# Re-spreading the adaLN modulation dot products over the first feed-forward pass and the mix phase

A Trainium2 kernel in Tile, reviewed for correctness before it was run.

## The reference

~~~python
import jax, jax.numpy as jnp
from jax import lax
import numpy as np
D_MODEL = 1024
BATCH = 1
SEQ = 512
DEPTH = 2
HEAD_DIM = 64
MIX_WIDTH = D_MODEL
ATT_Q_HEADS = (MIX_WIDTH // 2) // HEAD_DIM
ATT_KV_HEADS = 2
ATT_GROUP = ATT_Q_HEADS // ATT_KV_HEADS
ATT_WIDTH = ATT_Q_HEADS * HEAD_DIM
ATT_KV_WIDTH = ATT_KV_HEADS * HEAD_DIM
WINDOW = 128
BLOCK = 128
RWKV_HEADS = (MIX_WIDTH // 4) // HEAD_DIM
RWKV_WIDTH = RWKV_HEADS * HEAD_DIM
DECAY_LORA = 64
ICLR_LORA = 64
GATE_LORA = 128
RWKV_GN_EPS = 64e-5
CONV_WIDTH = MIX_WIDTH - ATT_WIDTH - RWKV_WIDTH
CONV_K = 3
ATT_PROJ_WIDTH = ATT_WIDTH + 2 * ATT_KV_WIDTH
RWKV_SIZES = (RWKV_WIDTH, RWKV_WIDTH, RWKV_WIDTH, DECAY_LORA, ICLR_LORA, GATE_LORA)
RWKV_PROJ_WIDTH = 3 * RWKV_WIDTH + DECAY_LORA + ICLR_LORA + GATE_LORA
CONV_PROJ_WIDTH = 3 * CONV_WIDTH
PROJ_WIDTH = ATT_PROJ_WIDTH + RWKV_PROJ_WIDTH + CONV_PROJ_WIDTH
D_FF = 2816
N_MOD = 9
EPS = 1e-6
kernel_name = "hymba_style_hybrid_swa_rwkv7_shortconv_macaron_adaln"
def rms_norm(x, gain):
    xf = x.astype(jnp.float32)
    y = xf * lax.rsqrt(jnp.mean(xf * xf, axis=-1, keepdims=True) + EPS)
    return (y * gain.astype(jnp.float32)).astype(x.dtype)
def swiglu(x, w_in, w_out):
    gate, up = jnp.split(x @ w_in, 2, axis=-1)
    return (jax.nn.silu(gate) * up) @ w_out
def token_shift(p):
    return jnp.pad(p, ((0, 0), (1, 0), (0, 0)))[:, :-1]
def sliding_window_sink_attention(qkv, q_gain, k_gain, sinks):
    B, T, _ = qkv.shape
    nb = T // BLOCK
    q, k, v = jnp.split(qkv, [ATT_WIDTH, ATT_WIDTH + ATT_KV_WIDTH], axis=-1)
    q = rms_norm(q.reshape(B, T, ATT_Q_HEADS, HEAD_DIM), q_gain)
    k = rms_norm(k.reshape(B, T, ATT_KV_HEADS, HEAD_DIM), k_gain)
    v = v.reshape(B, T, ATT_KV_HEADS, HEAD_DIM)
    qb = q.reshape(B, nb, BLOCK, ATT_KV_HEADS, ATT_GROUP, HEAD_DIM)
    def band(z):
        zb = z.reshape(B, nb, BLOCK, ATT_KV_HEADS, HEAD_DIM)
        prev = jnp.pad(zb, ((0, 0), (1, 0), (0, 0), (0, 0), (0, 0)))[:, :-1]
        return jnp.concatenate([prev, zb], axis=2)
    kb, vb = band(k), band(v)
    scores = jnp.einsum('bnqhgd,bnkhd->bnhgqk', qb, kb).astype(jnp.float32) * (HEAD_DIM ** -0.5)
    blk = jnp.arange(nb)[:, None, None] * BLOCK
    q_pos = blk + jnp.arange(BLOCK)[None, :, None]
    k_pos = blk - BLOCK + jnp.arange(2 * BLOCK)[None, None, :]
    diff = q_pos - k_pos
    mask = (k_pos >= 0) & (diff >= 0) & (diff < WINDOW)
    scores = jnp.where(mask[None, :, None, None], scores, -jnp.inf)
    sink = sinks.astype(jnp.float32).reshape(ATT_KV_HEADS, ATT_GROUP)[None, None, :, :, None, None]
    sink = jnp.broadcast_to(sink, scores.shape[:-1] + (1,))
    probs = jax.nn.softmax(jnp.concatenate([scores, sink], axis=-1), axis=-1)[..., :-1]
    out = jnp.einsum('bnhgqk,bnkhd->bnqhgd', probs.astype(v.dtype), vb)
    return out.reshape(B, T, ATT_WIDTH)
def rwkv7_time_mix(p, mu, w0, w_w2, a0, w_a2, w_g2, k_k, k_a, r_k, gn_w, gn_b):
    B, T, _ = p.shape
    f32 = jnp.float32
    p = p + mu * (token_shift(p) - p)
    r, k, v, wd, ad, gd = jnp.split(p, np.cumsum(RWKV_SIZES)[:-1].tolist(), axis=-1)
    r, k, v = r.astype(f32), k.astype(f32), v.astype(f32)
    w_log = -jax.nn.softplus(-(w0 + jnp.tanh(wd) @ w_w2).astype(f32)) - 0.5
    decay = jnp.exp(-jnp.exp(w_log))
    a = jax.nn.sigmoid((a0 + ad @ w_a2).astype(f32))
    g = (jax.nn.sigmoid(gd) @ w_g2).astype(f32)
    kk = (k * k_k).reshape(B, T, RWKV_HEADS, HEAD_DIM)
    kk = kk / jnp.maximum(jnp.linalg.norm(kk, axis=-1, keepdims=True), 1e-12)
    k = k * (1.0 + (a - 1.0) * k_a)
    hs = lambda z: z.reshape(B, T, RWKV_HEADS, HEAD_DIM)
    r, k, v, a, decay = hs(r), hs(k), hs(v), hs(a), hs(decay)
    def step(S, inp):
        r_t, w_t, k_t, v_t, kk_t, a_t = inp
        s_kk = jnp.einsum('bhvk,bhk->bhv', S, kk_t)
        S = (S * w_t[:, :, None, :] - s_kk[..., None] * (kk_t * a_t)[:, :, None, :]
             + v_t[..., None] * k_t[:, :, None, :])
        return S, jnp.einsum('bhvk,bhk->bhv', S, r_t)
    xs = tuple(jnp.swapaxes(z, 0, 1) for z in (r, decay, k, v, kk, a))
    S0 = jnp.zeros((B, RWKV_HEADS, HEAD_DIM, HEAD_DIM), f32)
    _, y = lax.scan(step, S0, xs)
    y = jnp.swapaxes(y, 0, 1)
    mean = jnp.mean(y, axis=-1, keepdims=True)
    var = jnp.mean(jnp.square(y - mean), axis=-1, keepdims=True)
    y = ((y - mean) * lax.rsqrt(var + RWKV_GN_EPS)).reshape(B, T, RWKV_WIDTH) * gn_w + gn_b
    bonus = jnp.sum(r * k * r_k, axis=-1, keepdims=True) * v
    y = (y + bonus.reshape(B, T, RWKV_WIDTH)) * g
    return y.astype(p.dtype)
def short_conv_mix(p, conv_w):
    b_gate, c_gate, h = jnp.split(p, [CONV_WIDTH, 2 * CONV_WIDTH], axis=-1)
    u = c_gate * h
    y = lax.conv_general_dilated(u, conv_w[:, None, :].astype(u.dtype), window_strides=(1,),
                                 padding=[(CONV_K - 1, 0)], dimension_numbers=('NWC', 'WIO', 'NWC'),
                                 feature_group_count=CONV_WIDTH)
    return b_gate * y
def setup_inputs(seed: int = 0) -> dict:
    key = jax.random.key(seed)
    ks = iter(jax.random.split(key, 32))
    nrm = lambda shape, s: jax.random.normal(next(ks), shape, jnp.float32) * s
    L, D = DEPTH, D_MODEL
    return {
        'x': nrm((BATCH, SEQ, D), 1.0),
        'c': nrm((BATCH, D), 1.0),
        'w_ada': nrm((L, D, N_MOD * D), 0.1 * D ** -0.5),
        'b_ada': nrm((L, N_MOD * D), 0.01),
        'g_ffn1': 1.0 + nrm((L, D), 0.05),
        'w_ffn1_in': nrm((L, D, 2 * D_FF), D ** -0.5),
        'w_ffn1_out': nrm((L, D_FF, D), D_FF ** -0.5),
        'g_mix': 1.0 + nrm((L, D), 0.05),
        'w_mix_in': nrm((L, D, PROJ_WIDTH), D ** -0.5),
        'w_mix_out': nrm((L, MIX_WIDTH, D), MIX_WIDTH ** -0.5),
        'att_q_gain': 1.0 + nrm((L, HEAD_DIM), 0.05),
        'att_k_gain': 1.0 + nrm((L, HEAD_DIM), 0.05),
        'att_sinks': nrm((L, ATT_Q_HEADS), 1.0),
        'rwkv_mu': jax.random.uniform(next(ks), (L, RWKV_PROJ_WIDTH), jnp.float32),
        'rwkv_w0': jax.random.uniform(next(ks), (L, RWKV_WIDTH), jnp.float32, -6.0, -1.0),
        'rwkv_w_w2': nrm((L, DECAY_LORA, RWKV_WIDTH), 0.1 * DECAY_LORA ** -0.5),
        'rwkv_a0': nrm((L, RWKV_WIDTH), 0.1),
        'rwkv_a_w2': nrm((L, ICLR_LORA, RWKV_WIDTH), 0.1 * ICLR_LORA ** -0.5),
        'rwkv_g_w2': nrm((L, GATE_LORA, RWKV_WIDTH), GATE_LORA ** -0.5),
        'rwkv_k_k': 1.0 + nrm((L, RWKV_WIDTH), 0.1),
        'rwkv_k_a': 1.0 + nrm((L, RWKV_WIDTH), 0.1),
        'rwkv_r_k': nrm((L, RWKV_HEADS, HEAD_DIM), 0.1),
        'rwkv_gn_w': 1.0 + nrm((L, RWKV_WIDTH), 0.05),
        'rwkv_gn_b': nrm((L, RWKV_WIDTH), 0.01),
        'conv_w': nrm((L, CONV_K, CONV_WIDTH), CONV_K ** -0.5),
        'g_ffn2': 1.0 + nrm((L, D), 0.05),
        'w_ffn2_in': nrm((L, D, 2 * D_FF), D ** -0.5),
        'w_ffn2_out': nrm((L, D_FF, D), D_FF ** -0.5),
    }
def reference(x, c, w_ada, b_ada, g_ffn1, w_ffn1_in, w_ffn1_out, g_mix, w_mix_in, w_mix_out,
              att_q_gain, att_k_gain, att_sinks, rwkv_mu, rwkv_w0, rwkv_w_w2, rwkv_a0, rwkv_a_w2,
              rwkv_g_w2, rwkv_k_k, rwkv_k_a, rwkv_r_k, rwkv_gn_w, rwkv_gn_b, conv_w,
              g_ffn2, w_ffn2_in, w_ffn2_out):
    h = x
    B = x.shape[0]
    c_act = jax.nn.silu(c)
    for l in range(DEPTH):
        mod = (c_act @ w_ada[l] + b_ada[l]).reshape(B, N_MOD, D_MODEL)
        sh1, sc1, gt1, sh2, sc2, gt2, sh3, sc3, gt3 = [mod[:, i, None, :] for i in range(N_MOD)]
        hn = rms_norm(h, g_ffn1[l]) * (1.0 + sc1) + sh1
        h = h + 0.5 * (1.0 + gt1) * swiglu(hn, w_ffn1_in[l], w_ffn1_out[l])
        hn = rms_norm(h, g_mix[l]) * (1.0 + sc2) + sh2
        proj = hn @ w_mix_in[l]
        p_att, p_rwkv, p_conv = jnp.split(proj, [ATT_PROJ_WIDTH, ATT_PROJ_WIDTH + RWKV_PROJ_WIDTH], axis=-1)
        y_att = sliding_window_sink_attention(p_att, att_q_gain[l], att_k_gain[l], att_sinks[l])
        y_rwkv = rwkv7_time_mix(p_rwkv, rwkv_mu[l], rwkv_w0[l], rwkv_w_w2[l], rwkv_a0[l], rwkv_a_w2[l],
                                rwkv_g_w2[l], rwkv_k_k[l], rwkv_k_a[l], rwkv_r_k[l], rwkv_gn_w[l], rwkv_gn_b[l])
        y_conv = short_conv_mix(p_conv, conv_w[l])
        mixed = jnp.concatenate([y_att, y_rwkv, y_conv], axis=-1) @ w_mix_out[l]
        h = h + (1.0 + gt2) * mixed
        hn = rms_norm(h, g_ffn2[l]) * (1.0 + sc3) + sh3
        h = h + 0.5 * (1.0 + gt3) * swiglu(hn, w_ffn2_in[l], w_ffn2_out[l])
    return h
_drawn_inputs = setup_inputs
def setup_inputs(seed=0):
    import zlib
    import numpy as np
    out = dict(_drawn_inputs(seed))
    spreads = {}
    factors = {'att_q_gain': 6.777,
     'att_k_gain': 7.327,
     'att_sinks': 12.419,
     'rwkv_w_w2': 8.0,
     'rwkv_a0': 3.526,
     'rwkv_a_w2': 3.645,
     'rwkv_gn_w': 3.338,
     'rwkv_gn_b': 8.0}
    for name, (base, spread) in spreads.items():
        noise = np.random.default_rng([zlib.crc32(name.encode()), seed]).standard_normal(out[name].shape)
        drawn = base * np.exp(spread * noise) if base else spread * noise
        out[name] = __import__('jax').numpy.asarray(drawn.astype(out[name].dtype))
    for name, factor in factors.items():
        out[name] = (out[name] * factor).astype(out[name].dtype)
    return out
~~~

## The kernel before

This version passed the check below.

Parts that the change does not touch are left out, as marked.

~~~python
import math
from contextlib import ExitStack, contextmanager, nullcontext
import concourse.bass as bass
import concourse.tile as tile
from concourse import mybir
from concourse._compat import with_exitstack
F32 = mybir.dt.float32
F32R = mybir.dt.float32r
I32 = mybir.dt.int32
AF = mybir.ActivationFunctionType
ALU = mybir.AluOpType
AXL = mybir.AxisListType
ORDER = mybir.DependencyInfo(mybir.DependencyClass.Sync, mybir.DependencyReason.DATA)
P = 128
D = 1024
T = 512
L = 2
KD = D // P
FF = 2816
NF = FF // P
EPS = 1e-6
GN_EPS = 64e-5
NB = T // P
CH = 64
NC = T // CH
HB = math.exp(-0.5) / 2
BASE = 16
QE = False
TILES = ("key", "value", "q0", "q1", "q2", "q3", "lo", "k0", "r0", "v0", "c0", "u0", "o0", "k1", "r1", "v1", "gate", "c1", "u1", "o1")
STEPS = ("c0","w1","S00","x0","w1","C00","x1","c1","w1",4,"q0","q1",4,"q2","q3","D01","x2","x3","T0",4,"q4","q5","D02","x4","x5",4,"q6","q7",2,"T1",2,"u","D03","v","x6","x7","D11",2,"r","S10",1,"a0","a1","C10",1,"n0","n1","a2","l0","a3","l1","n2","n3",2,"S12","a4","l2","a5","l3",2,"C12","S13","n4","n5","a6","l4","a7","l5",2,"C13","n6","n7",1,"l6","l7",1)
PAD = 26
GAP = 448
GROUPS = ((0, 12), (12, 22))
DOTS = {
    (0, 0): {1: (0, 1, 2, 3, 4, 5, 6, 7), 2: (0, 1, 2, 3, 0), 4: (0, 1, 2, 3), 5: (4, 5, 6, 7), 6: (4, 5, 6, 7), 7: (4, 5, 6, 7), 8: (5, 6, 7), 9: (6, 7), 10: (7,)},
    (0, 6): {2: (0, 1, 2, 3), 3: (4, 5, 6, 7), 4: (2, 3, 4, 5), 5: (6, 7, 2, 3), 6: (5, 6, 7, 4), 7: (5, 6, 7, 4), 8: (5, 6, 7), 9: (6, 7), 10: (7,)},
    (1, 6): {2: (0, 1), 3: (4, 5), 4: (2, 3), 5: (6,)},
}
DOTS[1, 0] = DOTS[0, 6]
MIX_DOTS = ("q1", "q2", "q3", "q3", "q3", "sum", "sum", "root", "root", "lo", "lo", "k0", "r0")
RWKV_WORK, ATT_WORK, FILL_WORK = 29.8, 15.2, 129.6
def _columns(spec):
    cols, n = {}, 0
    for name, w in spec:
        cols[name] = (n, n + w)
        n += w
    return cols, n
PAR, NPAR = _columns((
    ("b_ada", 72), ("g1", 8), ("gm", 8), ("g2", 8), ("qg", 1), ("kg", 1), ("sinks", 8),
    ("mu", 8), ("w0", 2), ("a0", 2), ("kk", 2), ("ka", 2), ("rk", 2), ("gnw", 2), ("gnb", 2),
    ("cw", 6),
))
CON, NCON = _columns((
    ("ident", P), ("bones", P), ("su", CH), ("iu", CH), ("diag", CH),
    ("lev0", CH), ("lev1", CH), ("i64", CH), ("mc", P), ("mp", P), ("mq", P),
))
@with_exitstack
def trunk_kernel(ctx, tc, ins, out, layers=L, phases=("ffn1", "mix", "ffn2")):
    nc = tc.nc
    PSUM = bass.MemoryType.PSUM
    const = ctx.enter_context(tc.tile_pool(name="const", bufs=1))
    small_ = ctx.enter_context(tc.tile_pool(name="small", bufs=2))
    hp_ = ctx.enter_context(tc.tile_pool(name="hres", bufs=1))
    wp = ctx.enter_context(tc.tile_pool(name="wp", bufs=3))
    hn0 = ctx.enter_context(tc.tile_pool(name="hn0", bufs=2))
    hnp = ctx.enter_context(tc.tile_pool(name="hnp", bufs=2 * KD - 2))
    hnp.tile([P, GAP // 4], F32, name="gap", tag="gap", bufs=1)
    sp = ctx.enter_context(tc.tile_pool(name="sp", bufs=2))
    ps = ctx.enter_context(tc.tile_pool(name="ps", bufs=4, space=PSUM))
    dram = ctx.enter_context(tc.tile_pool(name="dram", bufs=1, space=bass.MemoryType.DRAM))
    tt, stt, ts = nc.vector.tensor_tensor, nc.vector.scalar_tensor_tensor, nc.vector.tensor_scalar
    act, mm = nc.scalar.activation, nc.tensor.matmul
    def E(name="e", dt=F32):
        return sp.tile([P, T], dt, name=name, tag="e", bufs=4)
    BANKS = ("mm", "r0", "r1", "x")
    turn = [0]
    def psum(shape, name, tag="x"):
        return ps.tile(shape, F32, name=name, tag=tag, bufs=2)
    def psmm(tags=("mm",)):
        turn[0] += 1
        return psum([P, T], "ps_mm", tags[turn[0] % len(tags)])
    def mm3(acc, w, k, x, sl, start, stop):
        wH, wL, xH, xL = w[0][:, k], w[1][:, k], x[0][:, sl], x[1][:, sl]
        mm(acc, wH, xH, start=start, stop=False)
        mm(acc, wH, xL, start=False, stop=False)
        mm(acc, wL, xH, start=False, stop=stop)
    def mm6(acc, w, k, x, start, stop):
        for n, (a, b) in enumerate(((0, 0), (0, 1), (1, 0))):
            for sl in HALVES:
                mm(acc[:, sl], w[a][:, k], x[b][:, sl], start=start and n == 0 and sl is HALVES[0], stop=stop and n == 2, skip_group_check=True)
    def split(hi, lo, src):
        nc.scalar.copy(hi, src)
        return nc.vector.tensor_sub(lo, src, hi.bitcast(F32))
    def rows_of(k, names):
        pool = hnp if k else hn0
        return tuple(pool.tile([P, T], F32R, name=n, tag="hn") for n in names)
    ALL = slice(0, T)
    HALVES = (slice(0, T // 2), slice(T // 2, T))
    rows = (slice(0, CH), slice(CH, P))
    cT = const.tile([P, KD], F32, name="cT")
    nc.sync.dma_start(cT, ins["cT"])
    con = const.tile([P, NCON], F32, name="con")
    nc.sync.dma_start(con[:, :P], ins["con"][:, :P])
    h = [hp_.tile([P, T], F32, name=f"h{i}") for i in range(KD)]
    par = const.tile([P, L, NPAR], F32, name="par")
    nc.sync.dma_start(par, ins["par"])
    const.tile([P, PAD], F32, name="pad")
    cact = const.tile([P, KD], F32, name="cact")
    act(cact, cT, AF.Silu)
    ones_f = sp.tile([P, P], F32, name="ones_f", tag="e", bufs=4)
    nc.vector.memset(ones_f, 1.0)
    ones_r = const.tile([P, P], F32R, name="ones_r")
    nc.scalar.copy(ones_r, ones_f)
    ones = ones_r.bitcast(F32)
    zero = const.tile([P, CH], F32, name="zero")
    nc.vector.memset(zero, 0.0)
    part = const.tile([P, 1], F32, name="part")
    nc.vector.memset(part, 1.0 / 32)
    vals = {}
    for name, v in (("eps", EPS), ("eps64", 64 * EPS), ("gneps", GN_EPS), ("nhb", -HB)):
        t = const.tile([P, 1], F32, name=f"v_{name}")
# ... lines 122 to 140 left out
    def ada_plan(plan, bufs, crow):
# ... lines 142 to 151 left out
        def dot(p, behind=None):
# ... lines 153 to 156 left out
            if (l, i) not in mod:
                mod[l, i] = const.tile([P, KD], F32, name=f"mod{l}_{i}")
            k0 = begun.setdefault((l, i), k)
            with tc.issue_after(behind.ins) if behind else nullcontext():
                ada_dot(mod[l, i][:, k : k + 1], rows[n], crow[0])
                if k == KD - 1 or n == len(last) - 1:
                    v = mod[l, i][:, k0 : k + 1]
                    tt(v, v, prm(l, "b_ada")[:, i * KD + k0 : i * KD + k + 1], ALU.add)
            done[0] += 1
            load(p)
        return load, dot
    def new_ss():
        return sp.tile([P, T], F32, name="ss", tag="ss")
# ... lines 170 to 181 left out
    def norm(l, g, ish, isc, ss, whole_=False):
        hn = [rows_of(k, ("hnH", "hnL")) for k in range(KD)]
        gm = small_.tile([P, KD], F32, name="gmod", tag="gmod")
# ... lines 185 to 197 left out
        def spread(sl):
            r, pt = rstd[sl.start], psum([P, T // 2], "ps_rstd", "r0" if sl.start and not whole_ else "x")
            for b in range(2):
                mm(pt[:, b * P : (b + 1) * P], r[:, b : b + 1].to_broadcast([P, P]), cst("ident"), start=True, stop=True)
# ... lines 202 to 215 left out
    loads = []
    lows = [None]
    lead = [HALVES]
    def load_w(src, n=KD, raw=None, pair=None, here=False, parts=False):
        w = raw or wp.tile([P, KD, P], F32, name="wraw", tag="wraw", bufs=2)
        wH, wL = pair or (wp.tile([P, KD, P], F32R, name=x, tag=x, bufs=4) for x in ("wH", "wL"))
        if not here:
            loads.append(nc.sync.dma_start(w[:, :n], src))
        if parts:
            nc.scalar.copy(wH, w)
            return wH, wL, lambda: nc.vector.tensor_sub(wL, w, wH.bitcast(F32))
        lows[0] = split(wH[:, :n], wL[:, :n], w[:, :n])
        return wH, wL
    @contextmanager
# ... lines 230 to 234 left out
    def projector(srcs, hn, tags, pts=None, ahead=0, ready=None):
# ... lines 236 to 254 left out
        for n in range(n0, len(srcs)):
            fetch(n + 1 + ahead)
            w = ws[n]
            pt = psum([P, T], "ps_mm", "r0") if n == n0 == 3 else psmm(tags)
            for k in range(KD):
                mm6(pt, w, k, hn[k], k == 0, k == KD - 1)
# ... lines 261 to 269 left out
    HAND = {mybir.EngineType.DVE, mybir.EngineType.Activation}
# ... lines 271 to 314 left out
    def ffn(l, w_in, w_pair, w_s, hn, im, ss, upcoming, then, ready, first=None, late=None):
        H2 = T // 2
        NP = NF // 2
        NU = (NP + 1) // 2
        lo_, hi_ = HALVES
        with tc.tile_pool(name="act", bufs=1) as ap_:
            com = {n: tuple(ap_.tile([P, 4, H2], F32R, name=x, tag="com", bufs=8) for x in ("comH", "comL")) for n in ("P1", "P2", "T3", "T4")}
            ap_.tile([P, (512 - GAP) // 4], F32, name="gap", tag="gap")
            R = [ap_.tile([P, 2, 2, T], F32, name="raw", tag="raw", bufs=NU) for _ in range(NU)]
# ... lines 324 to 330 left out
            def hl(w):
                pair = tuple(wp.tile([P, KD, P], F32R, name=x, tag=x, bufs=4) for x in ("wH", "wL"))
# ... lines 333 to 347 left out
            def combine(name):
                tags = {"P1": "third", "P2": "sum1", "T3": "third"} if first else {"P1": "crep", "P2": "sum1", "T3": "crep"}
                q = sums["P2"] if name == "T4" else ap_.tile([P, 4, H2], F32, name="q", tag=tags[name], bufs=1)
# ... lines 351 to 362 left out
            P1, P2, T3, T4 = ([tuple(t[:, k] for t in com[n]) for k in range(4)] for n in ("P1", "P2", "T3", "T4"))
            B11, B21, B22 = ([tuple(t[:, sl] for t in hn[k0 + k]) for k in range(4)] for k0, sl in ((0, lo_), (4, lo_), (4, hi_)))
            def prod(pt, w, x, start, parts=(0, 1)):
                for i in parts:
# ... lines 367 to 374 left out
            crow = []
            load_rows, dot_ = ada_plan(list(DOTS[l, im].items()), [flat(R[n // 2][:, n % 2]) for n in range(4, 4 + 8)], crow)
            def begin_rows():
                crow.append(ap_.tile([P, D], F32, name="crow", tag="crep", bufs=1))
                nc.sync.dma_start(crow[0], silu_c[0])
            def dots(behind, p):
                dot_(p, behind)
            def pair_in(p):
                load_rows(p)
                A = lambda g, kh: w_pair[l, p, g, kh]
                turns = ("r0", "r1") if p % 2 else ("r1", "r0")
                pD, pF, pG = (psum([P, 2, H2], n, t) for n, t in zip(("ps_d", "ps_f", "ps_g"), ("mm",) + turns))
                X = R[p // 2][:, p % 2]
                half_ = lambda n: E(n).rearrange("p (i t) -> p i t", i=2)
                alone, second_ = p == n_first == 2, p == n_first + 1 == 3
                S = raw(A(1, 0), ("sum0", "sum1")[p % 2], after_="a00")
                nc.gpsimd.dma_start(S, A(1, 1), accum_op=ALU.add)
                with queue_behind(order["s2"] if second_ else None):
                    S_ = hl(S)
# ... lines 394 to 411 left out
                waiting.clear()
                dots(done[0], p)
                with queue_behind(taken if alone else None):
                    second = hl(S)
# ... lines 416 to 430 left out
                mark = tt(S, S, a01, ALU.add)
                dots(mark, p)
                with queue_behind(copied if alone else None):
                    last = hl(S)
                prod(pF, last, B22, False)
                mark = tt(s2, pF, s2, ALU.add)
                act(s2, s2, AF.Silu)
                dots(mark, p)
                third = hl(a00)
                prod(pD, third, T3, False)
                mark = tt(up, pD, up, ALU.add)
                dots(mark, p)
                tt(X[:, :, hi_], up, s2, ALU.mult)
                mark = corner(X)
                dots(mark, p)
                def rest(between=None):
                    prod(pD, hl(raw(A(1, 1))), T4, False)
# ... lines 448 to 455 left out
            def sum_of(u):
                n, src = 4 * size[u], [w_s[l, 1, kh, :, tall[u]].rearrange("p k m c -> p (k m) c") for kh in range(2)]
                if u < 5:
                    S_[u] = ap_.tile([P, KD, P], F32, name="sum", tag=("sum1", "third", "crep", "first", "sum0")[u], bufs=1)
                else:
                    S_[u] = hnp.tile([P, 4, P], F32, name="rowk", tag="hn")
# ... lines 462 to 464 left out
            def out_product(rest):
                cg = small_.tile([P, KD], F32, name="cg", tag="cg")
                for c, v in ((slice(0, 4), -0.5), (slice(4, 8), 0.5)):
                    ts(cg[:, c], mod[l, im + 2][:, c], v, v, ALU.mult, ALU.add)
                pD, pF, pG = ([psum([P, 2, H2], n, t) for _ in range(2)] for n, t in (("ps_d", "x"), ("ps_f", "mm"), ("ps_g", "r0")))
                kept, late_rows = {}, {}
                def block(ks, mh, kh):
                    return w_s[l, mh, kh, :, ks].rearrange("p k m c -> p (k m) c")
                def row_tile(k):
                    return (hn0 if k < 2 else hnp).tile([P, 4, P], F32, name="rowk", tag="hn")
                def load(name, u):
# ... lines 476 to 485 left out
                    elif name == "Y" and u < 4:
                        w = wp.tile([P, KD, P], F32, name="wraw", tag="wraw", bufs=2)
# ... lines 488 to 495 left out
                    elif name == "W":
                        early[u] = wp.tile([P, KD, P], F32, name="wraw", tag="wraw", bufs=2) if u != 2 else flat(spare[3]).rearrange("p (k c) -> p k c", c=P)
# ... lines 498 to 505 left out
                    if name == "A1":
                        pool, tag, bufs = (ap_, "com", 8) if u in (2, 3) else (wp, "wraw", 2)
                        w = pool.tile([P, KD, P], F32, name="wraw", tag=tag, bufs=bufs)
                        queued(nc.sync, w[:, :n], block(tall[u], 0, 1))
                    elif name == "A3":
                        if u < 5:
                            w = ap_.tile([P, KD, P], F32, name="sum", tag=("sum1", "third", "crep", "first", "sum0")[u], bufs=1)
                        else:
                            w = hnp.tile([P, 4, P], F32, name="rowk", tag="hn")
# ... lines 515 to 524 left out
                def weights(name, u):
                    if name == "A3" and u > 1:
                        w = ap_.tile([P, 2, KD, P], F32R, name="wHL", tag="raw", bufs=NU)
                        pair = (w[:, 0], w[:, 1])
                    elif name == "A3":
                        pair = tuple(ap_.tile([P, KD, P], F32R, name=x, tag="com", bufs=8) for x in ("wH", "wL"))
                    else:
                        pair = tuple(wp.tile([P, KD, P], F32R, name=x, tag=x, bufs=4) for x in ("wH", "wL"))
# ... lines 533 to 542 left out
                def halves(name, u):
                    a, d, b, c = parts(u)
                    x = ap_.tile([P, 2, 2, H2], F32R, name="xs", tag="com", bufs=8)
# ... lines 546 to 665 left out
                    prepare(end - 2)
                    ahead(0, early[0], True)
                    prepare(end - 1)
                    ahead(1, early[1], True)
                    nothing(end - 2)
                    nothing(end - 1)
                    update(5, range(4))
                    prepare(end)
                    sqs = squares(hi_, range(4))
                    total(sqs, hi_)
                    nothing(end)
                    ahead(2, early[2], True)
                    prepare(end + 1)
                    nothing(end + 1)
                    stats(hi_)
                    load("W", 3)
                    prepare(end + 2)
                    nothing(end + 2)
                    spread(hi_)
                    prepare(end + 3)
                    nothing(end + 3)
                    nothing(end + 4)
                    apply(hi_, range(4))
                    for n, m in enumerate(unit(len(units) - 1)):
                        update(6, (m,))
                        sqs = squares(lo_, (m,))
                        if n < 3:
                            apply(hi_, range(4 + n, 5 + n))
                            total(sqs, lo_)
                    stats(lo_, sqs[0])
                    if silu:
                        act(E("none")[:, :1], vals["eps"], AF.Silu)
                    apply(hi_, range(7, KD))
                    spread(lo_)
                    apply(lo_, range(KD))
                    ahead(3, early[3], True)
                    lead[0] = (hi_, lo_)
                    low_()
                    return ()
            when = dict(zip((9, 11, 12, 13, 14, 15) if first else range(6), (0, 1, "P1", "P2", "T3", "T4")))
            beside = lambda m: m in when and (combine if type(when[m]) is str else whole)(when[m])
            for p in range(NP):
                if p < n_first:
                    X = R[p // 2][:, p % 2]
                    for i in range(2):
                        j = 2 * p + i
                        pg = next(tiles)
                        beside(2 * j)
                        pu = next(tiles)
                        if j == 1 and not first:
                            load_rows(1)
                        if first and not crow:
                            begin_rows()
                            load_rows(0)
                        if first and j == 6:
                            load_rows(3)
                        s = E("silu")
                        if first and j < 2:
                            rstd, bias = late
                            up = E("up")
                            tt(s, pg, rstd, ALU.mult)
                            act(s, s, AF.Silu, bias=bias[:, 2 * j : 2 * j + 1])
                            stt(up, pu, -1.0, rstd, ALU.mult, ALU.mult)
                            mark = stt(X[:, i], up, bias[:, 2 * j + 1 : 2 * j + 2], s, ALU.subtract, ALU.mult)
                        else:
                            act(s, pg, AF.Silu)
                            mark = stt(X[:, i], s, -1.0, pu, ALU.mult, ALU.mult)
                        if i:
                            mark = corner(X)
                        beside(2 * j + 1)
                        if first:
                            for _ in range(5 - i if p == 1 else 3):
                                dots(mark, p)
                else:
                    if not crow:
                        begin_rows()
                    after[0] = loads[-2] if p <= n_first + 1 else None
                    pair_in(p)
                    after[0] = None
            return out_product(waiting.pop())
    def mix(l, hn, ss, mp, then, ready):
        wi, wo1, wo2 = ins["wmi"], ins["wmo1"], ins["wmo2"]
        def small(name, w, bufs=2):
            return mp.tile([P, w], F32, name=name, tag=name, bufs=bufs)
        def pair(name):
            return rows_of(name != "y4", (name + "H", name + "L"))
        def S(q, name, shape=(P, T)):
            return mp.tile(list(shape), F32, name=f"{name}{q}", tag=f"s{q}", bufs=8)
        def U(q, name, shape):
            return mp.tile(shape, F32, name=f"{name}{q}", tag=f"u{q}", bufs=4)
        def EQ(q, name):
            return mp.tile([P, T], F32, name=name, tag=f"e{q}", bufs=2)
        def EA(name):
            return mp.tile([P, T], F32, name=name, tag="ea", bufs=3)
        def A(name):
            return mp.tile([P, T], F32, name=name, tag="att", bufs=2)
        def headsum(src, name, tag="x"):
            pt = psum([P, T], name, tag)
            mm(pt, cst("bones"), src, start=True, stop=True)
            return pt
        def behind(m, other):
            if other is not None:
                tc.add_manual_dep(m.ins, other.ins.name, ORDER, reason="neighbours on the array run together")
        chunks = lambda t: t.rearrange("p (c t) -> p c t", t=CH)
        blocks = lambda t: t.rearrange("p (b c) -> p b c", c=P)
        lw = mp.tile([P, 2 * P], F32, name="lw", tag="lw")
        nc.sync.dma_start(lw, ins["lora"][l])
        mu, cwp = prm(l, "mu"), prm(l, "cw")
        cm = small_.tile([P, KD], F32, name="cm", tag="cg")
        ts(cm, mod[l, 5], 1.0, None, ALU.add)
        done = set()
        k_, r_, v_, yr = {}, {}, {}, {}
        got = {}
        def shifted(pt, j, z):
            act(z, pt, AF.Copy, scale=got["om"][:, j : j + 1])
            got["moved"] = stt(z[:, 1:], pt[:, : T - 1], mu[:, j : j + 1], z[:, 1:], ALU.mult, ALU.add)
            return z
        def products():
            tiles = projector([wi[l, n] for n in range(20)], hn, ("mm",), ready=ready)
            later = []
            def tile_():
                pt = None
                while pt is None:
                    pt = next(tiles)
                    if pt is None:
# ... lines 791 to 800 left out
            tt(gqk, prm(l, "qg"), prm(l, "kg"), ALU.mult)
            got.update(om=om, w0h=w0h, a0h=a0h)
            qr = mp.tile([P, 4, T], F32, name="qr", tag="qr")
            rq = small("rq", NB * 8)
            got.update(qr=qr, rq=rq)
            sqs, yc, conv, seen = [], [], {}, set()
            into = {"r": r_, "k": k_, "v": v_}
            own = [U(1, n, [P, D]) for n in ("crow", "wada", "wada", "wada")]
            load_rows, dot = ada_plan([(n, (n % 3,)) for n in range(len(MIX_DOTS))], own[1:], own)
            nc.gpsimd.dma_start(own[0], silu_c[0])
            load_rows(1)
            def dots(name):
                for n, at in enumerate(MIX_DOTS):
                    if at == name:
                        dot(n, got["moved"])
            for name in TILES:
                pt = yield from tile_()
                seen.add(name)
                kind, q = name[0], int(name[1]) if name[1:].isdigit() else None
                if name == "key":
                    sq = EA("ksq")
                    act(sq, pt, AF.Square)
                    kt = A("kt")
                    nc.scalar.copy(kt, pt)
                    got["kt"] = kt
                    def scale_key(sq, kt):
                        pk = headsum(sq, "ps_ks")
                        rk = EA("rk")
                        act(rk, pk, AF.Sqrt, bias=vals["eps"], scale=1.0 / CH)
                        nc.vector.reciprocal(rk, rk)
                        stt(kt, kt, gqk, rk, ALU.mult, ALU.mult)
                    later.append([2, lambda sq=sq, kt=kt: scale_key(sq, kt)])
                elif name == "value":
                    vr = EA("vr")
                    nc.scalar.copy(vr, pt)
                    yield
                    pv = psum([P, NB, P], "ps_vt")
                    for b in range(NB):
                        nc.tensor.transpose(pv[:, b], vr[:, b * P : (b + 1) * P], cst("ident"))
                    got["V"] = blocks(A("V"))
                    nc.scalar.copy(got["V"], pv)
                elif kind == "q":
                    nc.scalar.copy(qr[:, q], pt)
                    got["moved"] = lows[0]
                    sqs.append(E("qsq") if QE else S(q % 2, "qsq"))
                    act(sqs[-1], pt, AF.Square)
                    if len(sqs) == 4:
                        dots("q3")
                        yield
                        pq = psum([P, T], "ps_q")
                        with tc.manual_schedule(engines={mybir.EngineType.PE}):
                            for i in range(4):
                                mm(pq[32 * i : 32 * i + 32], cst("bones")[:, CH - 16 : CH + 16], sqs[i], start=True, stop=True)
                        qs = EA("qsum")
                        nc.scalar.copy(qs, pq)
                        got["moved"] = lows[0]
                        dots("sum")
                        yield
                        pq = psum([P, NB, P], "ps_qt")
                        for b in range(NB):
                            nc.tensor.transpose(pq[:, b], qs[:, b * P : (b + 1) * P], cst("ident"))
                        act(rq.rearrange("p (b i g) -> p b i g", i=4, g=2), pq.rearrange("p b (i g r) -> p b i g r", i=4, g=2)[:, :, :, :, 0], AF.Sqrt, bias=vals["eps64"])
                        got["moved"] = nc.vector.reciprocal(rq, rq)
                        dots("root")
                elif name == "lo":
                    got["lo"] = shifted(pt, 6, S(1, "lo"))
                    act(got["lo"][:64], got["lo"][:64], AF.Tanh)
                elif kind in into:
                    into[kind][q] = shifted(pt, {"r": 0, "k": 2, "v": 4}[kind] + q, S(q, kind))
                elif name == "gate":
                    gd = shifted(pt, 7, mp.tile([P, T], F32, name="gd", tag="gd"))
                    act(gd, gd, AF.Tanh, scale=0.5)
                    ts(gd, gd, 0.5, 0.5, ALU.mult, ALU.add)
                    got["gd"] = gd
                elif kind == "c":
                    cc = EA("conv_c")
                    nc.scalar.copy(cc, pt)
                    conv[q] = cc
                elif kind == "u":
                    u = EA("conv_u")
                    tt(u, pt, conv[q], ALU.mult)
                    cv = mp.tile([P, T], F32, name="conv_y", tag="cv", bufs=1) if q == 0 else EA("conv_y")
                    ts(cv, u, cwp[:, 4 + q : 5 + q], None, ALU.mult)
                    stt(cv[:, 1:], u[:, : T - 1], cwp[:, 2 + q : 3 + q], cv[:, 1:], ALU.mult, ALU.add)
                    stt(cv[:, 2:], u[:, : T - 2], cwp[:, q : q + 1], cv[:, 2:], ALU.mult, ALU.add)
                    conv[q] = cv
                else:
                    cv = conv[q]
                    tt(cv, pt, cv, ALU.mult)
                    yc.append(cv)
                if name != "q3":
                    dots(name)
                if seen >= {"key", "value", "q0", "q1", "q2", "q3"}:
                    done.add("att")
                for q in range(2):
                    if seen >= {"lo", f"k{q}", f"r{q}", f"v{q}"}:
                        done.add(f"rwkv{q}")
            xs = [pair(f"y{k}") for k in range(6)]
            for k in (4, 5):
                split(*xs[k], yc[k - 4])
            done.add("in")
            while "ya" not in done:
                yield "stuck"
            for k in range(4):
                split(*xs[k], qr[:, k])
            got["xs"] = xs
            for i in range(KD - 2):
                w = load_w(wo1[l, i, :, :6], 6)
                pt = psmm()
                for k in (4, 5, 0, 1, 2, 3):
# ... lines 911 to 914 left out
            for i in (6, 7):
                hl = tuple(mp.tile([P, KD, P], F32R, name=x, tag="u0", bufs=4) for x in ("wH", "wL"))
                last.append((i, load_w(wo1[l, i], KD, None, hl), psmm()))
            got["last"] = last
            for i, w, pt in last:
                for n, k in enumerate((4, 0, 1, 2, 3, 5)):
# ... lines 921 to 923 left out
        def rwkv(q):
            R = f"r{q}"
            c1 = slice(q, q + 1)
            cw = slice(q * P, (q + 1) * P)
            lo = got["lo"]
            pw, pa = (psum([P, T], n, R) for n in ("ps_w", "ps_a"))
            with tc.manual_schedule(engines={mybir.EngineType.PE}):
                for sl in HALVES:
                    for pt, r in ((pw, rows[0]), (pa, rows[1])):
                        mm(pt[:, sl], lw[r, cw], lo[r, sl], start=True, stop=True, skip_group_check=True)
            yield 1.7
            kp = prm(l, "kk")[:, c1]
            sq = EQ(q, "kksq")
            act(sq, k_[q], AF.Square, scale=kp)
            d0 = EQ(q, "decay")
            act(d0, pw, AF.Tanh, bias=got["w0h"][:, c1], scale=0.5)
            act(d0, d0, AF.Exp, bias=vals["nhb"], scale=-HB)
            a_ = S(q, "a")
            act(a_, pa, AF.Tanh, bias=got["a0h"][:, c1], scale=0.5)
            pk = headsum(sq, "ps_kk", R)
            yield 0.9
# ... lines 945 to 967 left out
            AR = U(q, "AR", [P, 2, NC, CH])
# ... lines 969 to 977 left out
            def pairs(src, name, other):
                M = U(q, name, [P, 2, NB, 2, CH])
# ... lines 980 to 993 left out
            LT = B_[:, :, :, 0]
            dl = dram.tile([P, 2 * NB, CH], F32, name="dl", tag=f"dl{q}", bufs=2)
            nc.sync.dma_start(dl, LT.rearrange("p e b t -> p (e b) t"))
            NM = CH // BASE
            NT = 2 * NM * 2 * NB
            square = lambda t: t[:NT, : BASE * BASE].rearrange("p (t u) -> p t u", u=BASE)
            G = square(EQ(q, "G"))
# ... lines 1001 to 1006 left out
            V_ = square(EQ(q, "inv"))
            nc.gpsimd.memset(V_, 0.0)
            nc.gpsimd.memset(V_.rearrange("p t u -> p (t u)")[:, :: BASE + 1], 1.0)
            for s in range(BASE - 1):
                n = BASE - 1 - s
                t = mp.tile([NT, BASE * BASE // 4], F32, name="elim", tag=f"el{q}")[:, : n * (s + 1)].rearrange("p (t u) -> p t u", u=s + 1)
                nc.gpsimd.tensor_tensor(t, G[:, s, s + 1 :].unsqueeze(2).to_broadcast([NT, n, s + 1]), V_[:, s : s + 1, : s + 1].to_broadcast([NT, n, s + 1]), ALU.mult)
                nc.gpsimd.tensor_tensor(V_[:, s + 1 :, : s + 1], V_[:, s + 1 :, : s + 1], t, ALU.subtract)
            di = dram.tile([2 * NM, 2 * NB, BASE, BASE], F32, name="di", tag=f"di{q}", bufs=2)
            nc.sync.dma_start(di.rearrange("m n t u -> (m n) t u"), V_)
            C_ = EQ(q, "C")[:, : 2 * NB * BASE].rearrange("p (n u) -> p n u", u=BASE)
            for m in range(2 * NM):
                nc.sync.dma_start(C_[m * BASE : (m + 1) * BASE], di[m].rearrange("n t u -> t n u"))
            AX = U(q, "AX", [P, 2, NB, 2, CH])
# ... lines 1021 to 1054 left out
            T_ = S(q, "T", (P, 2, NB, CH))
            TT = S(q, "TT", (P, 2, NB, CH))
# ... lines 1057 to 1060 left out
            X = S(q, "X", (P, 2, NB, CH))
# ... lines 1062 to 1087 left out
            GT = chunks(S(q, "GT"))
            N = chunks(S(q, "N"))
# ... lines 1090 to 1106 left out
            RT = S(q, "RT")
# ... lines 1108 to 1143 left out
            if q == 0:
                got["gw"] = mp.tile([P, 2 * P], F32, name="gw", tag="lw")
                nc.sync.dma_start(got["gw"], ins["gw2"][l])
            while "gd" not in got:
                yield 0.0
            pg = psum([P, T], "ps_g", R)
            mm(pg, got["gw"][:, cw], got["gd"], start=True, stop=True)
            tt(y, y, pg, ALU.mult)
            yr[q] = y
            yield 0.9
        def attention():
            kt, V, qr, rq = got["kt"], got["V"], got["qr"], got["rq"]
            snk = prm(l, "sinks").rearrange("p (i g) -> p g i", g=2)
            def scores(b):
                qs = slice(b * P, (b + 1) * P)
                both = [mp.tile([P, 4, P], F32, name="Sc", tag="Sc", bufs=2) for _ in range(2)]
# ... lines 1160 to 1257 left out
        raws = mp.tile([P, 2, KD, P], F32, name="wraw", tag="qr")
        for n in range(2):
# ... lines 1260 to 1266 left out
            steps[-1](n, raws[:, n])
        xs = got["xs"] + xr
        seq = lambda w, ks: [(w, k, xs[k]) for k in ks]
        return close([(i, pt, seq(w, (6, 7)), seq(w, (4, 0, 1, 2, 3, 5, 6, 7))) for i, w, pt in got["last"]], cm, ss, steps, (None, None))
    what = {"ffn1": ("g1", 0), "mix": ("gm", 3), "ffn2": ("g2", 6)}
    seq = [(l, p) for l in range(layers) for p in phases]
# ... lines 1273 to 1281 left out
    def begin(pool):
# ... lines 1283 to 1285 left out
        col = {n: pool.tile([P, KD], F32, name=n, tag=n) for n in ("sum", "gb", "gm0", "sh0")}
        w4, wH, wL = (pool.tile([P, 4, KD, P], dt, name=n, tag=n) for n, dt in (("w4", F32), ("w4H", F32R), ("w4L", F32R)))
        src = ins["w1i"][0, :2].rearrange("j g p k c -> p (j g) k c")
        wa, row = {}, {}
        def fetch(i, m):
            wa[i, m] = pool.tile([P, 2, D], F32, name="wada", tag="wada", bufs=6)
# ... lines 1292 to 1295 left out
        def sums(i, m):
# ... lines 1297 to 1301 left out
            x = wp.tile([P, 2 * P], F32, name="asum", tag="wL", bufs=4)
            nc.scalar.copy(x, pt)
            row[i, m] = x
        def columns(i, m):
            pt = psum([P, 2], "ps_col", "r0")
            for n in range(2):
                mm(pt[:, n : n + 1], row[i, m][:, n * P : (n + 1) * P], part, start=True, stop=True)
            made(i, m, pt)
        def dots(i, m):
            for n in range(2):
                ada_dot(col["sum"][:, 2 * m + n : 2 * m + n + 1], wa[i, m][:, n], crep)
            made(i, m, col["sum"][:, 2 * m : 2 * m + 2])
        def made(i, m, v):
            c = slice(2 * m, 2 * m + 2)
# ... lines 1316 to 1342 left out
        crep = pool.tile([P, D], F32, name="crep", tag="crep")
# ... lines 1344 to 1348 left out
        silu_c.append(dram.tile([P, D], F32, name="silu_c", tag="silu_c", bufs=1))
# ... lines 1350 to 1358 left out
        with tc.manual_schedule(engines=HAND | {mybir.EngineType.PE}):
# ... lines 1360 to 1373 left out
            r = pool.tile([P, NB], F32, name="rstd_t", tag="rstd_t")
            pts = [psum([P, T], "ps_mm", tag) for tag in ("mm", "mm", "r1", "r0")]
            def spread():
                pt = psum([P, T], "ps_rstd", "r0")
                for b in range(NB):
                    mm(pt[:, b * P : (b + 1) * P], r[:, b : b + 1].to_broadcast([P, P]), cst("ident"), start=True, stop=True)
# ... lines 1380 to 1385 left out
            for step in STEPS:
# ... lines 1387 to 1407 left out
                else:
                    {"S": sums, "C": columns, "D": dots}[step[0]](int(step[1]), int(step[2]))
        nc.sync.dma_start(silu_c[0], crep)
        pt = psum([P, T], "ps_brow")
# ... lines 1412 to 1421 left out
        bias = small_.tile([P, 4], F32, name="bias", tag="bias", bufs=1)
        nc.vector.tensor_copy(bias, pt)
        return hn, pts, (rstd, bias)
    with tc.tile_pool(name="first", bufs=1) as fp:
        hn, first, late = begin(fp)
    ready = None
    for n, (l, p) in enumerate(seq):
# ... lines 1429 to 1443 left out
        if p == "mix":
            with tc.tile_pool(name="mix", bufs=1) as mp:
# ... lines 1446 to 1451 left out
def lay_out(i):
# ... lines 1453 to 1471 left out
    cv = lambda j: np.r_[1792 + j * P : 1792 + (j + 1) * P]
    cols_ = {"key": np.r_[512:640], "value": np.r_[640:768], "lo": rw(6), "gate": rw(7)}
    cols_.update({f"q{j}": pairs[j * P : (j + 1) * P] for j in range(4)})
    for j in range(2):
# ... lines 1476 to 1507 left out
def kernel(**inputs):
# ... lines 1509 to 1513 left out
    ins = {k[3:]: nc.dram_tensor(k, v.shape, mybir.dt.from_np(v.dtype), kind="ExternalInput").ap() for k, v in arrays.items()}
    out = nc.dram_tensor("out", (KD, P, T), F32, kind="ExternalOutput").ap()
# ... lines 1516 to 1520 left out
~~~

## The change

The adaLN modulation columns are computed as Vector-engine row dots placed in gaps of the feed-forward and mix phases, following the `DOTS` and `MIX_DOTS` plans. The change starts this work earlier, with three dots in pair 0 of the very first feed-forward pass and their rows fetched by `load_rows(-1)`. In the mix phase it drops the dots crowded around `q3` and `sum` and adds one each behind `v0` and `c0`. This should relieve the Vector engine while the query statistics are being formed.

~~~diff
--- before.py
+++ after.py
@@ -31,14 +31,14 @@
 PAD = 26
 GAP = 448
 GROUPS = ((0, 12), (12, 22))
 DOTS = {
-    (0, 0): {1: (0, 1, 2, 3, 4, 5, 6, 7), 2: (0, 1, 2, 3, 0), 4: (0, 1, 2, 3), 5: (4, 5, 6, 7), 6: (4, 5, 6, 7), 7: (4, 5, 6, 7), 8: (5, 6, 7), 9: (6, 7), 10: (7,)},
+    (0, 0): {0: (0, 1, 2), 1: (3, 4, 5, 6, 7, 0, 1, 2), 2: (0, 1, 2, 3, 0), 4: (0, 1, 2, 3), 5: (4, 5, 6, 7), 6: (4, 5, 6, 7), 7: (4, 5, 6, 7), 8: (5, 6, 7), 9: (6, 7), 10: (7,)},
     (0, 6): {2: (0, 1, 2, 3), 3: (4, 5, 6, 7), 4: (2, 3, 4, 5), 5: (6, 7, 2, 3), 6: (5, 6, 7, 4), 7: (5, 6, 7, 4), 8: (5, 6, 7), 9: (6, 7), 10: (7,)},
     (1, 6): {2: (0, 1), 3: (4, 5), 4: (2, 3), 5: (6,)},
 }
 DOTS[1, 0] = DOTS[0, 6]
-MIX_DOTS = ("q1", "q2", "q3", "q3", "q3", "sum", "sum", "root", "root", "lo", "lo", "k0", "r0")
+MIX_DOTS = ("q1", "q2", "q3", "root", "root", "lo", "lo", "k0", "r0", "v0", "c0")
 RWKV_WORK, ATT_WORK, FILL_WORK = 29.8, 15.2, 129.6
 def _columns(spec):
     cols, n = {}, 0
     for name, w in spec:
@@ -715,9 +715,9 @@
                         if j == 1 and not first:
                             load_rows(1)
                         if first and not crow:
                             begin_rows()
-                            load_rows(0)
+                            load_rows(-1)
                         if first and j == 6:
                             load_rows(3)
                         s = E("silu")
                         if first and j < 2:
@@ -733,9 +733,9 @@
                         if i:
                             mark = corner(X)
                         beside(2 * j + 1)
                         if first:
-                            for _ in range(5 - i if p == 1 else 3):
+                            for _ in range(5 - i if p == 1 else 3 * (p + i > 0)):
                                 dots(mark, p)
                 else:
                     if not crow:
                         begin_rows()
@@ -852,10 +852,8 @@
                             for i in range(4):
                                 mm(pq[32 * i : 32 * i + 32], cst("bones")[:, CH - 16 : CH + 16], sqs[i], start=True, stop=True)
                         qs = EA("qsum")
                         nc.scalar.copy(qs, pq)
-                        got["moved"] = lows[0]
-                        dots("sum")
                         yield
                         pq = psum([P, NB, P], "ps_qt")
                         for b in range(NB):
                             nc.tensor.transpose(pq[:, b], qs[:, b * P : (b + 1) * P], cst("ident"))
~~~

## The check

The check is the build for the chip, then a run in the instruction-level simulator with its race detector on. The run must end, and the outputs must be finite and agree with the reference within bounds. The ways it can end:

A. it passes
B. a data race: two accesses to the same memory (SBUF, PSUM or DRAM) that nothing orders, a PSUM bank conflict among them
C. a semaphore race: a wait that different increments can meet, or an increment or clear that is not ordered with a wait and can change what the wait sees
D. deadlock or hang: instructions wait on each other for ever, whether the build finds the cycle, the simulator stops, or the run times out
E. NaN or inf turns up in an output or on the way
F. wrong values: finite, but they differ from the reference by more than the check allows
G. a read of memory that was never written or still holds another tile's data, or an access out of bounds
H. the build refuses the kernel: no space, an operand or instruction that the hardware rules do not allow, or a check of the builder such as low-precision accumulation
I. the chip stops the program with an error

## The review, before the run

The greatest risk is the column budget. The plans share one running sequence of modulation columns: each plan carries on where the previous one stopped, and `begun.setdefault((l, i), k)` exists for columns split between plans. The plan sizes must therefore add up.

**Count needed.** There are 2 layers × 9 vectors × 8 columns = 144. `begin` makes 16 of them: `STEPS` holds S/D 00, 01, 02, 03, 10, 11, 12, 13, at two columns each. That leaves 128.

**Before.**
- `DOTS[0,0]` has 8+5+4+4+4+4+3+2+1 = 35.
- `DOTS[0,6]` and `DOTS[1,0]` have 30 each.
- `DOTS[1,6]` has 7.
- `MIX_DOTS` has 13, used twice.
- 35+30+30+7+26 = 128, an exact fit with no slack.

**After.**
- `DOTS[0,0]` has 3+8+5+16+3+2+1 = 38.
- `MIX_DOTS` has 11, used twice.
- 38+30+30+7+22 = 127, one short.

**Running position, new plan.**
- Begin: 16.
- ffn1 layer 0: 54, so vectors 0–5 are complete, as `cm` needs.
- mix 0: 65, so vectors 6 and 7 are complete.
- ffn2 layer 0: 95.
- ffn1 layer 1: 125.
- mix 1: 136, which is exactly the end of vector 7 of layer 1.
- ffn2 layer 1: 143.

Before the change, mix 1 ended at 137, so the seven dots of `DOTS[1,6]` covered columns 1–7 of `mod[1, 8]`. Now they cover columns 0–6. Extra `dots(mark, p)` calls should not help, because the plan limits the work: pair 1 of the first pass already makes nine calls for eight entries. The branch `n == len(last) - 1` adds the bias to columns 0–6 only.

**Consumer.** `out_product` of the last feed-forward runs `ts(cg[:, c], mod[l, im + 2][:, c], v, v, ALU.mult, ALU.add)` over columns 0:4 and 4:8. Column 7 of `mod1_8` has no writer. The tile is in `const`, bufs=1, under its own name, so no earlier tile owned those bytes. The simulator holds NaN there. `cg[:, 7]` becomes NaN, and so does the gate on the last 128 output features. No semaphore or ordering rule can catch this, because there is no write to order against.

**Other places checked**
- Calls in the first pass: `3 * (p + i > 0)` gives 0 then 3 calls in pair 0 for three entries. Pair 1 gives 5+4 = 9 calls for eight, and pair 2 gives six for five. All planned entries can run.
- `load_rows(-1)`: the existing calls, `load_rows(1)` before step 2 and `load_rows(3)` before step 4, show that the argument admits the next step. So -1 fetches step 0, and `load(p)` at the end of `dot` fetches step 1.
- Row buffers: indices 0–7 are the slots of pairs 4–11 in `R`. Pairs 0–3 write `R[0]` and `R[1]`, so the new early rows overlap no activations. The order 0,1,2 | 3..7,0,1,2 | 0,1,2,3,0 reuses a buffer only after its previous dot, and Tile orders the DMA against that read.
- `crow`: `begin_rows()` still precedes the first dot.
- Mix names: `v0` and `c0` are in `TILES` and reach `dots(name)`. `got["moved"]` is set by then. Nothing left in `MIX_DOTS` names `sum`.
- Mix slots: `crow` and three `wada` tiles fill the four `u1` slots. Their last use moves from `r0` to `c0`, still ahead of `v1`, which gates `rwkv(1)`. No slot cycle appears.
- Intermediate deadlines: vectors 6 and 7 are complete after both mix phases (65 and 136), and the other norms and gates get theirs in time.
- PSUM, matmul flags and dtypes are unchanged.

The place that deserves the least trust is `DOTS[1, 6]`, left at seven entries although mix 1 no longer does the first column of `mod[1, 8]`. The residual doubt is how the missing write is reported: as NaN, as a read of unwritten memory, or through an unseen builder assertion.

A 7%, B 2%, C 1%, D 4%, E 55%, F 3%, G 22%, H 5%, I 1%.

Forecast: E.

## The result

The version read memory that it had not written, or went out of bounds.

~~~text
RuntimeError: Attempt to read data for sbuf tensor mod1_8_19868 (id: 2141) accessed memory that's partially uninitialized
~~~

## The repair

A later version passed the same check. Against the failing version:

~~~diff
--- before.py
+++ after.py
@@ -28,19 +28,19 @@
 QE = False
 TILES = ("key", "value", "q0", "q1", "q2", "q3", "lo", "k0", "r0", "v0", "c0", "u0", "o0", "k1", "r1", "v1", "gate", "c1", "u1", "o1")
 STEPS = ("c0","w1","S00","x0","w1","C00","x1","c1","w1",4,"q0","q1",4,"q2","q3","D01","x2","x3","T0",4,"q4","q5","D02","x4","x5",4,"q6","q7",2,"T1",2,"u","D03","v","x6","x7","D11",2,"r","S10",1,"a0","a1","C10",1,"n0","n1","a2","l0","a3","l1","n2","n3",2,"S12","a4","l2","a5","l3",2,"C12","S13","n4","n5","a6","l4","a7","l5",2,"C13","n6","n7",1,"l6","l7",1)
 PAD = 26
 GAP = 448
 GROUPS = ((0, 12), (12, 22))
 DOTS = {
     (0, 0): {0: (0, 1, 2), 1: (3, 4, 5, 6, 7, 0, 1, 2), 2: (0, 1, 2, 3, 0), 4: (0, 1, 2, 3), 5: (4, 5, 6, 7), 6: (4, 5, 6, 7), 7: (4, 5, 6, 7), 8: (5, 6, 7), 9: (6, 7), 10: (7,)},
     (0, 6): {2: (0, 1, 2, 3), 3: (4, 5, 6, 7), 4: (2, 3, 4, 5), 5: (6, 7, 2, 3), 6: (5, 6, 7, 4), 7: (5, 6, 7, 4), 8: (5, 6, 7), 9: (6, 7), 10: (7,)},
-    (1, 6): {2: (0, 1), 3: (4, 5), 4: (2, 3), 5: (6,)},
+    (1, 6): {2: (0, 1), 3: (4, 5), 4: (2, 3), 5: (6, 7)},
 }
 DOTS[1, 0] = DOTS[0, 6]
 MIX_DOTS = ("q1", "q2", "q3", "root", "root", "lo", "lo", "k0", "r0", "v0", "c0")
 RWKV_WORK, ATT_WORK, FILL_WORK = 29.8, 15.2, 129.6
 def _columns(spec):
     cols, n = {}, 0
     for name, w in spec:
         cols[name] = (n, n + w)
         n += w
~~~

## Why

**Fault.** The change removed one more modulation column from the plans than it added. `MIX_DOTS` went from 13 names to 11, and `mix` runs once per layer, so that removes four dots. `DOTS[0, 0]` went from 35 entries to 38 and runs once, so it adds three. `DOTS[1, 6]`, the last plan, kept seven entries.

**Count.** Two layers of nine vectors of eight columns make 144 columns. `begin` makes 16 of them, from eight S or D steps of two columns each.

| Plan | Before | After | Repaired |
|---|---|---|---|
| `begin` | 16 | 16 | 16 |
| `DOTS[0, 0]` | 35 | 38 | 38 |
| `MIX_DOTS`, layer 0 | 13 | 11 | 11 |
| `DOTS[0, 6]` | 30 | 30 | 30 |
| `DOTS[1, 0]` | 30 | 30 | 30 |
| `MIX_DOTS`, layer 1 | 13 | 11 | 11 |
| `DOTS[1, 6]` | 7 | 7 | 8 |
| Total | 144 | 143 | 144 |

**Order of events.** Before the change, the layer 1 mix plan ended at 137, so the last plan had columns 1 to 7 of vector 8 left. After it, the mix plan ends at 136. The seven dots of the last plan then cover columns 0 to 6 of `mod[1, 8]`, and nothing writes column 7.

In the last feed-forward, `l` is 1 and `im` is 6, so `out_product` reads `mod[1, 8]`. It runs `ts(cg[:, c], mod[l, im + 2][:, c], v, v, ALU.mult, ALU.add)`, where the second slice is `slice(4, 8)`. Three of those four columns are written and one is not. This matches the tensor name `mod1_8_19868` and the words "partially uninitialized". The simulator refused the read itself, before a value could travel on to an output.

**Repair.** The one changed line gives `DOTS[1, 6]` the entry `5: (6, 7)` in place of `5: (6,)`. The new 7 is a row-buffer index, and the extra entry is the missing dot. With it the last plan covers columns 0 to 7. The bias add, `tt(v, v, prm(l, "b_ada")...)`, then spans all eight columns as well, because it is taken at `k == KD - 1`.

This is a cure. The column is now computed; it is not filled with a constant to quiet the check. Buffer 7 is `R[5][:, 1]`, which no pair's `X` uses, since `p` only reaches 10. `DOTS[0, 6]` already places four dots at pair 5, so there are enough `dots` calls for two.

The repair leaves the other edits as they were: the new `DOTS[0, 0]`, `load_rows(-1)`, the factor `3 * (p + i > 0)`, the two deleted lines at `sum`, and the moved names in `MIX_DOTS`. They stand in the version that passed, so the check accepts dots placed there. Only the total was wrong.

**Not settled.** The message names the tensor but not the reading instruction. The body of `ada_plan` that steps from column to column is largely left out, so the running order across plans is inferred. The exact fit of 144 before the change and again after the repair supports it.

## On a chip

Very likely yes: the code has no write to column 7 of `mod[1, 8]`, so the gate for the last 128 features would be built from whatever bytes that SBUF column held, and no ordering rule would stop it. This rests on the code; nothing shown states what unwritten SBUF holds on a chip, and a chip run is not run.

## The review in hindsight

The review found the cause exactly. It counted 128 of 128 before and 127 of 128 after, traced the shortfall to column 7 of `mod[1, 8]`, and named `DOTS[1, 6]` as the place of least trust. The repair changes that line alone.

It then chose another letter. The step that went wrong is "`cg[:, 7]` becomes NaN, and so does the gate on the last 128 output features." That assumed the simulator would let the read through and object only to a NaN further on.

The review's own account put an earlier event first. The `ts` over columns 4:8 of a tile with column 7 unwritten is already a read of memory that was never written, which is case G, and it comes before any NaN in `cg` or in an output. The code fixes that order. That the simulator refuses such a read by name, and does not merely pass NaN on, is shown by this run; the review left it as "residual doubt" and gave G 22%.

## What to carry to other kernels

When work is dealt out over hand-written plans that continue one shared sequence, add up all the plans against the amount needed, and weight each plan by how often it runs: a name removed from a per-layer plan counts once per layer. Then check the running position against each vector's reader, and look at the last plan, because a shortfall in the total ends up there, even if the edit did not touch that plan. When the consequence is a column that nobody writes, expect this simulator's first report at an instruction that reads it; here it named the tensor before any output was checked.
